# Reworked MoE routing path: router split by token block, single-comparison ranking with bf16 selection masks, and reordered ACT, DVE and PE work around the last norm

A Trainium2 kernel in raw Bass, reviewed for correctness before it was run.

## The reference

~~~python
import jax, jax.numpy as jnp
from jax import lax
import numpy as np
D_MODEL = 1024
BATCH = 1
SEQ = 256
DEPTH = 2
HEAD_DIM = 64
N_Q_HEADS = 8
N_KV_HEADS = 2
GQA_GROUP = N_Q_HEADS // N_KV_HEADS
ATTN_WIDTH = N_Q_HEADS * HEAD_DIM
KV_WIDTH = N_KV_HEADS * HEAD_DIM
WINDOW = 128
BLOCK = 128
CONV_WIDTH = D_MODEL - ATTN_WIDTH
CONV_KERNEL = 31
IN_PROJ_WIDTH = ATTN_WIDTH + 2 * KV_WIDTH + 2 * CONV_WIDTH
D_FF_DENSE = 2816
N_EXPERTS = 8
TOP_K = 2
D_FF_EXPERT = 3584
N_DENSE = (DEPTH + 1) // 2
N_MOE = DEPTH // 2
NORM_EPS = 1e-6
kernel_name = "hybrid_swa_sink_conformer_moe"
def rms_norm(x, g):
    xf = x.astype(jnp.float32)
    y = xf * lax.rsqrt(jnp.mean(xf * xf, axis=-1, keepdims=True) + NORM_EPS)
    return (y * g.astype(jnp.float32)).astype(x.dtype)
def layer_norm(x, g, b):
    xf = x.astype(jnp.float32)
    mu = jnp.mean(xf, axis=-1, keepdims=True)
    var = jnp.mean(jnp.square(xf - mu), axis=-1, keepdims=True)
    y = (xf - mu) * lax.rsqrt(var + NORM_EPS)
    return (y * g.astype(jnp.float32) + b.astype(jnp.float32)).astype(x.dtype)
def alibi_slopes():
    h = jnp.arange(1, N_Q_HEADS + 1, dtype=jnp.float32)
    return jnp.exp2(-8.0 * h / N_Q_HEADS)
def sliding_window_attention(q, k, v, sinks):
    B, S = q.shape[0], q.shape[1]
    nb = S // BLOCK
    qb = q.reshape(B, nb, BLOCK, N_KV_HEADS, GQA_GROUP, HEAD_DIM)
    def band(t):
        t = t.reshape(B, nb, BLOCK, N_KV_HEADS, HEAD_DIM)
        prev = jnp.pad(t, ((0, 0), (1, 0), (0, 0), (0, 0), (0, 0)))[:, :-1]
        return jnp.concatenate([prev, t], axis=2)
    kb, vb = band(k), band(v)
    scores = jnp.einsum('bnqkgd,bnskd->bnkgqs', qb, kb,
                        preferred_element_type=jnp.float32) * (HEAD_DIM ** -0.5)
    dist = (jnp.arange(BLOCK)[:, None] + BLOCK) - jnp.arange(2 * BLOCK)[None, :]
    valid = (dist >= 0) & (dist < WINDOW)
    first_blk_pad = (jnp.arange(nb)[:, None, None] == 0) & (jnp.arange(2 * BLOCK) < BLOCK)[None, None, :]
    valid = valid[None] & ~first_blk_pad
    slopes = alibi_slopes().reshape(N_KV_HEADS, GQA_GROUP)
    scores = scores - slopes[:, :, None, None] * dist.astype(jnp.float32)
    scores = jnp.where(valid[None, :, None, None], scores, -jnp.inf)
    sink = jnp.broadcast_to(sinks.astype(jnp.float32).reshape(N_KV_HEADS, GQA_GROUP, 1, 1),
                            scores.shape[:-1] + (1,))
    probs = jax.nn.softmax(jnp.concatenate([scores, sink], axis=-1), axis=-1)[..., :-1]
    out = jnp.einsum('bnkgqs,bnskd->bnqkgd', probs.astype(v.dtype), vb)
    return out.reshape(B, S, ATTN_WIDTH)
def conformer_conv(u, gate, w_dw, b_dw, ln_g, ln_b):
    h = u * jax.nn.sigmoid(gate)
    hp = jnp.pad(h, ((0, 0), (CONV_KERNEL - 1, 0), (0, 0)))
    h = lax.conv_general_dilated(hp, w_dw[:, None, :].astype(h.dtype), window_strides=(1,),
                                 padding='VALID', dimension_numbers=('NWC', 'WIO', 'NWC'),
                                 feature_group_count=CONV_WIDTH) + b_dw
    h = layer_norm(h, ln_g, ln_b)
    return jax.nn.silu(h)
def dense_swiglu(h, w_gate, w_up, w_down):
    return (jax.nn.silu(h @ w_gate) * (h @ w_up)) @ w_down
def moe_swiglu(h, w_router, w_gate, w_up, w_down):
    B, S, D = h.shape
    t = h.reshape(-1, D)
    logits = (t @ w_router).astype(jnp.float32)
    top_v, top_i = lax.top_k(logits, TOP_K)
    top_w = jax.nn.softmax(top_v, axis=-1)
    combine = jnp.sum(jax.nn.one_hot(top_i, N_EXPERTS, dtype=jnp.float32) * top_w[..., None], axis=1)
    out = jnp.zeros_like(t)
    for e in range(N_EXPERTS):
        y = (jax.nn.silu(t @ w_gate[e]) * (t @ w_up[e])) @ w_down[e]
        out = out + combine[:, e:e + 1].astype(t.dtype) * y
    return out.reshape(B, S, D)
def setup_inputs(seed: int = 0) -> dict:
    key = jax.random.key(seed)
    ks = jax.random.split(key, 24)
    f32 = jnp.float32
    nrm = lambda k, shape, scale: jax.random.normal(k, shape, f32) * scale
    return {
        "x": nrm(ks[0], (BATCH, SEQ, D_MODEL), 1.0),
        "attn_norm_g": 1.0 + nrm(ks[1], (DEPTH, D_MODEL), 0.02),
        "w_in": nrm(ks[2], (DEPTH, D_MODEL, IN_PROJ_WIDTH), D_MODEL ** -0.5),
        "q_norm_g": 1.0 + nrm(ks[3], (DEPTH, HEAD_DIM), 0.02),
        "k_norm_g": 1.0 + nrm(ks[4], (DEPTH, HEAD_DIM), 0.02),
        "sinks": nrm(ks[5], (DEPTH, N_Q_HEADS), 0.5),
        "conv_w": nrm(ks[6], (DEPTH, CONV_KERNEL, CONV_WIDTH), CONV_KERNEL ** -0.5),
        "conv_b": nrm(ks[7], (DEPTH, CONV_WIDTH), 0.02),
        "conv_ln_g": 1.0 + nrm(ks[8], (DEPTH, CONV_WIDTH), 0.02),
        "conv_ln_b": nrm(ks[9], (DEPTH, CONV_WIDTH), 0.02),
        "w_out": nrm(ks[10], (DEPTH, D_MODEL, D_MODEL), D_MODEL ** -0.5),
        "ffn_norm_g": 1.0 + nrm(ks[11], (DEPTH, D_MODEL), 0.02),
        "dense_w_gate": nrm(ks[12], (N_DENSE, D_MODEL, D_FF_DENSE), D_MODEL ** -0.5),
        "dense_w_up": nrm(ks[13], (N_DENSE, D_MODEL, D_FF_DENSE), D_MODEL ** -0.5),
        "dense_w_down": nrm(ks[14], (N_DENSE, D_FF_DENSE, D_MODEL), D_FF_DENSE ** -0.5),
        "w_router": nrm(ks[15], (N_MOE, D_MODEL, N_EXPERTS), D_MODEL ** -0.5),
        "moe_w_gate": nrm(ks[16], (N_MOE, N_EXPERTS, D_MODEL, D_FF_EXPERT), D_MODEL ** -0.5),
        "moe_w_up": nrm(ks[17], (N_MOE, N_EXPERTS, D_MODEL, D_FF_EXPERT), D_MODEL ** -0.5),
        "moe_w_down": nrm(ks[18], (N_MOE, N_EXPERTS, D_FF_EXPERT, D_MODEL), D_FF_EXPERT ** -0.5),
    }
def reference(x, attn_norm_g, w_in, q_norm_g, k_norm_g, sinks, conv_w, conv_b, conv_ln_g,
              conv_ln_b, w_out, ffn_norm_g, dense_w_gate, dense_w_up, dense_w_down,
              w_router, moe_w_gate, moe_w_up, moe_w_down):
    B, S, _ = x.shape
    o_k = ATTN_WIDTH
    o_v = o_k + KV_WIDTH
    o_c = o_v + KV_WIDTH
    o_g = o_c + CONV_WIDTH
    for layer in range(DEPTH):
        h = rms_norm(x, attn_norm_g[layer])
        proj = h @ w_in[layer]
        q = proj[..., :o_k].reshape(B, S, N_Q_HEADS, HEAD_DIM)
        k = proj[..., o_k:o_v].reshape(B, S, N_KV_HEADS, HEAD_DIM)
        v = proj[..., o_v:o_c].reshape(B, S, N_KV_HEADS, HEAD_DIM)
        q = rms_norm(q, q_norm_g[layer])
        k = rms_norm(k, k_norm_g[layer])
        attn_out = sliding_window_attention(q, k, v, sinks[layer])
        conv_out = conformer_conv(proj[..., o_c:o_g], proj[..., o_g:], conv_w[layer],
                                  conv_b[layer], conv_ln_g[layer], conv_ln_b[layer])
        x = x + jnp.concatenate([attn_out, conv_out], axis=-1) @ w_out[layer]
        h = rms_norm(x, ffn_norm_g[layer])
        if layer % 2 == 0:
            i = layer // 2
            x = x + dense_swiglu(h, dense_w_gate[i], dense_w_up[i], dense_w_down[i])
        else:
            i = layer // 2
            x = x + moe_swiglu(h, w_router[i], moe_w_gate[i], moe_w_up[i], moe_w_down[i])
    return x
_drawn_inputs = setup_inputs
def setup_inputs(seed=0):
    import zlib
    import numpy as np
    out = dict(_drawn_inputs(seed))
    spreads = {}
    factors = {'q_norm_g': 3.058, 'k_norm_g': 5.324, 'sinks': 2.879}
    for name, (base, spread) in spreads.items():
        noise = np.random.default_rng([zlib.crc32(name.encode()), seed]).standard_normal(out[name].shape)
        drawn = base * np.exp(spread * noise) if base else spread * noise
        out[name] = __import__('jax').numpy.asarray(drawn.astype(out[name].dtype))
    for name, factor in factors.items():
        out[name] = (out[name] * factor).astype(out[name].dtype)
    return out
~~~

## The kernel before

This version passed the check below.

Parts that the change does not touch are left out, as marked.

~~~python
from contextlib import ExitStack
import concourse.bass as bass
from concourse import mybir
F32 = mybir.dt.float32
F32R = mybir.dt.float32r
I32 = mybir.dt.int32
ALU = mybir.AluOpType
ACT = mybir.ActivationFunctionType
AX = mybir.AxisListType
P = 128
WINDOW = 128
RAW_RING = 6
PART_RING = 3
SLOT = 2048
TERMS = ((0, 0), (0, 1), (1, 0))
def hybrid_trunk(nc, x, attn_norm_g, w_in, q_norm_g, k_norm_g, sinks, conv_w, conv_b, conv_ln_g,
                 conv_ln_b, w_out, ffn_norm_g, dense_w_gate, dense_w_up, dense_w_down,
                 w_router, moe_w_gate, moe_w_up, moe_w_down, out):
    _, S, D = x.shape
    L, _, IN_W = w_in.shape
    HD = q_norm_g.shape[1]
    NH = sinks.shape[1]
    TAPS, CW = conv_w.shape[1], conv_w.shape[2]
    AW = NH * HD
    KVW = (IN_W - AW - 2 * CW) // 2
    NKV = KVW // HD
    DFF = dense_w_gate.shape[2]
    NE, EFF = moe_w_gate.shape[1], moe_w_gate.shape[3]
    NB = S // P
    KC = D // P
    CC = CW // P
    HP = NH // 2
    PAD = TAPS - 1
    QUAD = 32
    TG = (TAPS + 3) // 4
    CG = CW // QUAD
    REP = S + 4 * (TG - 1)
    T1_BANK = (0, 1, 6, 7)
    CHANNEL_SLOT = {(0, 0): 0, (0, 1): 1, (1, 0): 2, (1, 1): 6}
    Q_SLOT, KV_SLOT, OUT_SLOT = 3, 5, 7
    PROB_BANK = (0, 6, 4)
    CONV_BANK = 4
    EPS = 1e-6
    assert NB == 2 and KC == 8 and CC == 4 and HD == 64 and NKV == 2 and NH == 8 and L == 2
    FRONT_SLOTS = 11
    DG = DFF // 256
    EG = EFF // 512
    S_FRONT = [0, FRONT_SLOTS + 3 * DG]
    S_DENSE = FRONT_SLOTS
    S_MOE = S_FRONT[1] + FRONT_SLOTS
    PAIR = 6 * 2 * EG
    S_OVER = S_MOE + NE * EG * 6
    OVER = 6 * EG
    def at(i, per, const):
        return const if i is None else i * per + const
    with ExitStack() as ctx:
        def sb(name, shape, dt=F32):
            return ctx.enter_context(nc.sbuf_tensor(name, shape, dt))
        def sem(name):
            return ctx.enter_context(nc.semaphore(name))
# ... lines 61 to 71 left out
        sc0 = sb("sc0", [P, NH, P + 1])
        work_a = sb("work_a", [P, 3072])
        work_b = sb("work_b", [P, NH * (2 * P + 1)])
        warm = sb("warm", [P, 24])
        row_factor = sb("row_factor", [P, NB, 8])
        ndist = sb("ndist", [P, 2 * P])
        ident = sb("ident", [P, P])
        ones = sb("ones", [P, P])
        mean_w = sb("mean_w", [P, P])
        tri = sb("tri", [P, P])
        pcol = sb("pcol", [P, 3, L, CC])
        taps = sb("taps", [P, L, TG, CC, 4])
        mask = sb("mask", [P, QUAD])
        qkg = sb("qkg", [P, 2, L])
        sink_b = sb("sink_b", [P, L, NH])
        eps_t = sb("eps_t", [P, 1])
        ss = sb("ss", [P, 4, NB])
        rms = sb("rms", [P, 4, NB])
        rstd = sb("rstd", [P, 4, NB])
# ... lines 91 to 96 left out
        wr = sb("wr", [P, KC, QUAD])
        gcols = sb("gcols", [P, 2 * L * KC])
        iota_c = sb("iota_c", [P, P])
        tok_i = sb("tok_i", [P, NB], I32)
        slot_tok = sb("slot_tok", [P, NE], I32)
        base_e = sb("base_e", [P, NE])
        base_ei = sb("base_ei", [P, NE], I32)
        tri8 = sb("tri8", [P, NE, NE])
        lg = sb("lg", [P, NB, NE])
        cmp_a = sb("cmp_a", [P, NB, NE, 2 * NE])
        rank = sb("rank", [P, NB, NE])
        selr = sb("selr", [P, 2, NB, NE])
        sel = sb("sel", [P, NB, NE])
        possel = sb("possel", [P, NB, NE])
        pos = sb("pos", [P, NB, NE])
        counts = sb("counts", [P, NB + 1, NE])
        exp_e = sb("exp_e", [P, NE])
        list_i = sb("list_i", [P, 2, NB], I32)
        place_a = sb("place_a", [P, NB, NE])
        place_b = sb("place_b", [P, 2, NB, NE])
        place_c = sb("place_c", [P, NE + 1, NE])
        tmp8 = sb("tmp8", [P, 2, NB, NE])
# ... lines 119 to 135 left out
        ps = ctx.enter_context(nc.psum_tensor("ps", [P, 8, 512], F32))
        MAX_OVER = (2 * S) // (P + 1)
        h_dram = nc.dram_tensor("h_rows", (S, D + 8), F32, kind="Internal").ap()
        slot_dram = nc.dram_tensor("slot_tokens", (S * NE, 1), I32, kind="Internal").ap()
        y_dram = nc.dram_tensor("y_slots", ((NE - 1 + MAX_OVER) * P + 1, D), F32, kind="Internal").ap()
        zero_r = sb("zero_r", [P, P], F32R)
        CONST_LOADS = 16 * (3 + 4)
        GAIN = (0, L * KC, KC, L * KC + KC)
        DVE_CONSTS = 8
        ZERO_ROW = (NE - 1 + MAX_OVER) * P
        LAST_STEP = (NE - 1) * EG
        GATHER_AT = 3
# ... lines 148 to 163 left out
        VEC = 3 * L * CC
# ... lines 165 to 223 left out
        SECOND = ((0, 6), (6, 11), (11, 16))
# ... lines 225 to 254 left out
        prod_done = sem("prod_done")
        act_turned = sem("act_turned")
        act_high_done = sem("act_high_done")
        act_low_done = sem("act_low_done")
        hT_plain_done = sem("hT_plain_done")
        router_scaled = sem("router_scaled")
        first_high_done = sem("first_high_done")
        first_low_done = sem("first_low_done")
        first_gathered = sem("first_gathered")
        ranked = sem("ranked")
        routed = sem("routed")
        sel_done = sem("sel_done")
        shifted = sem("shifted")
        zdiff_done = sem("zdiff_done")
        onehot_done = sem("onehot_done")
        over_ready = sem("over_ready")
        z_done = sem("z_done")
        counted = sem("counted")
        gathered = sem("gathered")
# ... lines 274 to 312 left out
        VAL, GATE = AW + 2 * KVW, AW + 2 * KVW + CW
# ... lines 314 to 334 left out
        ROWS = [(b, r) for b in range(NB) for r in range(2)]
# ... lines 336 to 439 left out
        def _(pool):
# ... lines 441 to 497 left out
            def list_tokens():
                pool.wait_ge(ranked, 1)
                for r in range(2):
                    link(pool.tensor_tensor(tmp8[:, r], selr[:, r], lg[:, :, :], ALU.mult))
                add_up(top_l[:, :, :], tmp8)
                link(pool.tensor_tensor(zt[:, :], top_l[:, 1], top_l[:, 0], ALU.subtract))
                pool.tensor_tensor(zt[:, :], zt[:, :], rstd[:, 3, :], ALU.mult).then_inc(zdiff_done, 1)
                pool.wait_ge(counts_copied, 1)
                link(pool.tensor_scalar(place_a[:, :, :], counts[:, 0:NB, :], float(NE), None, ALU.mult))
# ... lines 507 to 519 left out
            def place():
# ... lines 521 to 540 left out
                for b in range(NB):
                    pool.tensor_scalar(onehot[:, b, NE - 1], iota_c[:, :], possel[:, b, NE - 1:NE], None, ALU.is_equal).then_inc(last_onehot, 1)
            def pick(rows, t):
                for r in range(2):
                    link(pool.tensor_tensor(place_b[:, r], selr[:, r], t[:, :, :], ALU.mult))
                add_up(row_f[:, :, :], place_b)
                link(pool.tensor_scalar(row_f[:, :, :], row_f[:, :, :], float(ZERO_ROW), None, ALU.add))
                link(pool.tensor_copy(rows[:, :, :], row_f[:, :, :]))
            conv(0)
            pool.wait_ge(sinks_loaded, 16 * 3)
            pool.wait_ge(gain_ready, 1)
            pool.tensor_tensor(wr[:, :, 0:NE], wr[:, :, 0:NE], gcols[:, GAIN[3]:GAIN[3] + KC].unsqueeze(2).to_broadcast([P, KC, NE]), ALU.mult).then_inc(router_scaled, 1)
            pool.wait_ge(cat_low_done, 4)
            pool.memset(cacc[:, :, :], 0.0).then_inc(pool_consts, 1)
            pool.wait_ge(pool_consts, 13)
            pool.dma_start(y_dram[ZERO_ROW:ZERO_ROW + 1, :], cacc[0:1, :, :].rearrange("p c t -> p (c t)")).then_inc(zeros_stored, 16)
            for m in range(MAX_OVER):
                pool.dma_start(y_dram[(NE - 1 + m) * P:(NE + m) * P, :], cacc[:, :, :].rearrange("p c t -> p (c t)")).then_inc(zeros_stored, 16)
            pool.wait_ge(zeros_stored, 16 * (MAX_OVER + 1))
# ... lines 560 to 566 left out
            for b in range(NB):
                pool.wait_ge(x_added, 7 + 2 * b)
                pool.dma_start(h_dram[b * P:(b + 1) * P, 0:D], xr[:, b, :]).then_inc(h_stored, 16)
            pool.wait_ge(rstd_done, 1)
            for b in range(NB):
                pool.dma_start(h_dram[b * P:(b + 1) * P, D:D + 8], row_factor[:, b, :]).then_inc(h_stored, 16)
            list_tokens()
            pool.wait_ge(h_stored, 16 * 2 * NB)
# ... lines 575 to 578 left out
            def store(m, copied):
# ... lines 580 to 582 left out
                pool.sem_inc(y_free, 1)
            def fetch_rows(rows, done, fetched):
                for n, (b, r) in enumerate(ROWS):
                    if done + n:
                        pool.wait_ge(combined, done + n)
                    pool.indirect_dma_start(out=xrows[:, :], out_offset=None, in_=y_dram[:, :],
                                            in_offset=bass.IndirectOffsetOnAxis(ap=rows[:, r, b:b + 1], axis=0)).then_inc(fetched, 16)
            fetch(1)
            place()
# ... lines 592 to 600 left out
        def _(act):
            def high(s, i=None, per=0):
                act.wait_ge(landed[s % RAW_RING], at(i, per // RAW_RING * 16, 16 * (s // RAW_RING + 1)))
                if s >= PART_RING:
                    act.wait_ge(w_used, at(i, per, s - PART_RING + 1))
                act.activation(w_part[0][:, s % PART_RING, :], raw[:, s % RAW_RING, :], ACT.Copy).then_inc(w_high_done, 1)
            def turned_high(q, ks):
                for k in ks:
                    act.wait_ge(h_turned, KC // 2 * q + turned_bank(k) + 1)
                    if k % 4 > 1:
                        act.wait_ge(hT_low_done, KC * q + k - 1)
                    act.activation(hT[0][:, k, :], turned(k), ACT.Copy,
                                   scale=gcols[:, GAIN[q] + k:GAIN[q] + k + 1]).then_inc(hT_high_done, 1)
            def opening():
# ... lines 615 to 619 left out
                for n in range(2):
                    part = slice(n * SLOT // 4, (n + 1) * SLOT // 4)
                    act.activation(w_part[0][:, 0, part], raw[:, 0, part], ACT.Copy).then_inc(half_high_done, 1)
                turned_high(0, range(2, KC // 2))
                act.wait_ge(landed[0], 16)
                act.activation(w_part[0][:, 0, SLOT // 2:SLOT], raw[:, 0, SLOT // 2:SLOT], ACT.Copy).then_inc(w_high_done, 1)
                turned_high(0, range(KC // 2, KC))
                act.wait_ge(landed[1], 16)
                act.activation(w_part[0][:, 1, 0:SLOT // 2], raw[:, 1, 0:SLOT // 2], ACT.Copy).then_inc(half_high_done, 1)
                act.activation(w_part[0][:, 1, SLOT // 2:SLOT], raw[:, 1, SLOT // 2:SLOT], ACT.Copy).then_inc(w_high_done, 1)
                act.wait_ge(x_loaded[1], 16)
                act.activation(h_td[:, 1, :], xr[:, 1, :], ACT.Square, accum_out=ss[:, 0, 1:2]).then_inc(sq_done, 1)
                act.wait_ge(sq_done, 2)
                for b in range(NB):
                    act.activation(rms[:, 0, b:b + 1], ss[:, 0, b:b + 1], ACT.Sqrt, scale=1.0 / D, bias=eps_t[:, :]).then_inc(rms_done, 1)
            def norm(q, slots, split=True):
                done = 2 + 4 * (q - 1)
                act.wait_ge(x_added, 3 * (q - 1) + 1)
                act.activation(h_td[:, 0, :], xr[:, 0, :], ACT.Square, accum_out=ss[:, q, 0:1]).then_inc(sq_done, 1)
                act.wait_ge(sq_done, done + 1)
                act.activation(rms[:, q, 0:1], ss[:, q, 0:1], ACT.Sqrt, scale=1.0 / D, bias=eps_t[:, :]).then_inc(rms_done, 1)
                if split:
                    turned_high(q, range(KC // 2))
                if not split:
                    for j in range(2):
                        act.wait_ge(h_turned, KC // 2 * q + j + 1)
                        act.activation(hT_plain[:, j:4:2, :], ps[:, j, :].rearrange("p (k t) -> p k t", k=2), ACT.Copy).then_inc(hT_plain_done, 1)
                    for j in range(2):
                        act.activation(hT_plain[:, 4 + j:8:2, 0:P], late_turned(j)[:, :, 0:P], ACT.Copy).then_inc(hT_plain_done, 1)
                act.wait_ge(x_added, 3 * (q - 1) + 2)
                act.activation(h_td[:, 1, 0:D // 2], xr[:, 1, 0:D // 2], ACT.Square, accum_out=ss[:, q, 1:2]).then_inc(sq_done, 1)
                act.wait_ge(sq_done, done + 2)
                act.activation(ss_half[:, q, 0:1], ss[:, q, 1:2], ACT.Identity, scale=1.0 / D, bias=eps_t[:, :]).then_inc(sq_done, 1)
                if split:
                    turned_high(q, range(KC // 2, KC))
                act.wait_ge(x_added, 3 * (q - 1) + 3)
                act.activation(h_td[:, 1, D // 2:D], xr[:, 1, D // 2:D], ACT.Square, accum_out=ss_half[:, q, 1:2]).then_inc(sq_done, 1)
                if not split:
                    act.wait_ge(h_turned, KC // 2 * q + 3)
                    act.activation(hT_plain[:, 4:8:2, P:S], late_turned(0)[:, :, P:S], ACT.Copy).then_inc(hT_plain_done, 1)
                act.wait_ge(sq_done, done + 4)
                act.activation(rms[:, q, 1:2], ss_half[:, q, 1:2], ACT.Sqrt, scale=1.0 / D, bias=ss_half[:, q, 0:1]).then_inc(rms_done, 1)
                for slot in slots:
                    high(slot)
            def copy_rstd(q):
                act.wait_ge(rstd_spread, q + 1)
                act.activation(row_rstd, ps[:, 7 if q == 1 else 2, 0:S], ACT.Copy).then_inc(rstd_copied, 1)
            def conv_copy(l, c):
                act.wait_ge(conv_done, CC * l + c // 2 * 2 + 2)
# ... lines 669 to 673 left out
            def front(l):
# ... lines 675 to 694 left out
                for t in range(NB):
                    act.activation(q_sq[:, t, :], ps[:, t, :], ACT.Square, scale=rstd[:, 2 * l, t:t + 1]).then_inc(qk_sq_done, 1)
                high(b + 7)
                act.wait_ge(w_used, b + KV_SLOT + 1)
                kv = ps[:, 2, :].rearrange("p (b n) -> p b n", b=NB)
                for t in range(NB):
                    act.activation(k_sq[:, t, :], kv[:, t, 0:KVW], ACT.Square, scale=rstd[:, 2 * l, t:t + 1]).then_inc(qk_sq_done, 1)
                for t in range(NB):
                    act.activation(v_sb[:, t, :], kv[:, t, KVW:2 * KVW], ACT.Copy, scale=rstd[:, 2 * l, t:t + 1]).then_inc(v_done, 1)
                act.wait_ge(qk_ss_done, 2 * l + 2)
                act.activation(qkr[:, :], qkss[:, :], ACT.Sqrt, scale=1.0 / HD, bias=eps_t[:, :]).then_inc(qk_rms_done, 1)
                high(b + 8)
                load_table(ACT.Sigmoid)
                act.wait_ge(qk_turned, 2 * l + 1)
                act.activation(kT[:, :, :], ps[:, 3, :].rearrange("p (g t) -> p g t", g=NKV), ACT.Copy, scale=qkg[:, 1, l:l + 1]).then_inc(qkT_done, 1)
                act.wait_ge(qk_turned, 2 * l + 2)
                act.activation(qT[:, :, :], ps[:, 0:2, :].rearrange("p a (j t) -> p (a j) t", j=2), ACT.Copy, scale=qkg[:, 0, l:l + 1]).then_inc(qkT_done, 1)
# ... lines 712 to 763 left out
            def expert_steps(s, n, e, experts, following, i, pers):
                per_s, per_n, per_e = pers
                for k in range(experts * EG):
# ... lines 767 to 787 left out
                    if i is None and k == LAST_STEP:
                        act.wait_ge(slot_turned, 1)
                        act.activation(slot_of[:, :, :], ps[:, 3, 0:NB * P].rearrange("p (b t) -> p b t", b=NB), ACT.Copy).then_inc(slot_copied, 1)
                    if i is None and last:
                        for hf in range(2):
                            act.wait_ge(y_half, hf + 1)
                            act.activation(y_part[0][:, hf * 512:(hf + 1) * 512], ps[:, 4 + hf, :], ACT.Copy).then_inc(y_high_done, 1)
                    elif k % EG == EG - 1:
                        x_ = e + k // EG
                        act.wait_ge(w_used, at(i, per_s, t + (2 if last else 6)))
                        act.wait_ge(y_free, at(i, per_e, x_ + 1))
                        act.activation(y_sb, ps[:, 4:6, :].rearrange("p a n -> p (a n)"), ACT.Copy).then_inc(y_copied, 1)
            for n, g in enumerate((attn_norm_g, ffn_norm_g)):
                act.dma_start(gain_rows[n * L * KC:(n + 1) * L * KC, :], g.rearrange("l (k p) -> (l k) p", p=P)).then_inc(gain_rows_loaded, 16)
# ... lines 802 to 813 left out
            act.wait_ge(prod_done, 1)
            act.activation(act_part[0][:, 0, :], prod_t, ACT.Copy).then_inc(act_high_done, 1)
            high(b + 4)
            for f in range(DG - 1):
# ... lines 818 to 821 left out
                act.activation(silu_t, silu_t, ACT.Silu).then_inc(silu_done, 1)
                high(t + 4)
                act.wait_ge(prod_done, f + 2)
                act.activation(act_part[0][:, 1 - u, :], prod_t, ACT.Copy).then_inc(act_high_done, 1)
                high(t + 5)
            front(1)
            for j in range(2):
                high(S_MOE + j)
            norm(3, (), split=False)
            act.wait_ge(routed, 1)
            act.activation(lgT, ps[:, 4, 0:S], ACT.Copy).then_inc(lgT_ready, 1)
            high(S_MOE + 2)
            load_table(ACT.Exp)
            for k in range(KC):
                act.wait_ge(first_gathered, 2 * (k // 4) + k % 2 + 1)
                if k % 4 > 1:
                    act.wait_ge(first_low_done, k - 1)
                act.activation(xg[0][:, k, 0, :], first_rows(k), ACT.Copy, scale=gcols[:, GAIN[3] + k:GAIN[3] + k + 1]).then_inc(first_high_done, 1)
            act.wait_ge(first_high_done, KC)
            act.sem_inc(xg_high_done, 2)
# ... lines 842 to 862 left out
        def _(dve):
# ... lines 864 to 868 left out
            def low(s, i=None, per=0):
                dve.wait_ge(w_high_done, at(i, per, s + 1))
                r, q = s % RAW_RING, s % PART_RING
                dve.tensor_tensor(w_part[1][:, q, :], raw[:, r, :], w_part[0][:, q, :], ALU.subtract).then_inc(w_low_done, 1)
            def low_half(s, n):
                dve.wait_ge(w_high_done, s + 1)
                part = slice(n * SLOT // 2, (n + 1) * SLOT // 2)
                dve.tensor_tensor(w_part[1][:, s % PART_RING, part], raw[:, s % RAW_RING, part], w_part[0][:, s % PART_RING, part],
                                  ALU.subtract).then_inc((second_half_low, w_low_done)[n], 1)
            def turned_low(q, ks):
                for k in ks:
                    dve.wait_ge(hT_high_done, KC * q + k + 1)
                    dve.scalar_tensor_tensor(out=hT[1][:, k, :], in0=turned(k), scalar=gcols[:, GAIN[q] + k:GAIN[q] + k + 1],
                                             in1=hT[0][:, k, :], op0=ALU.mult, op1=ALU.subtract).then_inc(hT_low_done, 1)
            def spread(q):
                for b in range(NB):
                    dve.wait_ge(rms_done, 2 * q + b + 1)
                    link(dve.reciprocal(rstd[:, q, b:b + 1], rms[:, q, b:b + 1]))
                    dve.tensor_scalar(diag[:, b, :], ident[:, :], rstd[:, q, b:b + 1], None, ALU.mult).then_inc(diag_done, 1)
            def by_row_rstd(out_, in_):
                return dve.tensor_tensor(out_, in_, row_rstd.unsqueeze(1).to_broadcast([P, 2, S]), ALU.mult)
            HALVES = [(0, slice(0, D)), (1, slice(0, D // 2)), (1, slice(D // 2, D))]
# ... lines 891 to 904 left out
            def opening():
# ... lines 906 to 908 left out
                for n in range(2):
                    part = slice(n * SLOT // 4, (n + 1) * SLOT // 4)
                    dve.wait_ge(half_high_done, n + 1)
                    dve.tensor_tensor(w_part[1][:, 0, part], raw[:, 0, part], w_part[0][:, 0, part], ALU.subtract).then_inc(half_low_done, 1)
                turned_low(0, range(2, KC // 2))
                dve.wait_ge(w_high_done, 1)
                dve.tensor_tensor(w_part[1][:, 0, SLOT // 2:SLOT], raw[:, 0, SLOT // 2:SLOT], w_part[0][:, 0, SLOT // 2:SLOT], ALU.subtract).then_inc(w_low_done, 1)
                turned_low(0, range(KC // 2, KC))
                dve.wait_ge(half_high_done, 3)
                dve.tensor_tensor(w_part[1][:, 1, 0:SLOT // 2], raw[:, 1, 0:SLOT // 2], w_part[0][:, 1, 0:SLOT // 2], ALU.subtract).then_inc(second_half_low, 1)
                low_half(1, 1)
                spread(0)
# ... lines 921 to 928 left out
                low_half(s, 1)
                low(s + 1)
            def norm_for_routing():
                add_rows(3, 0)
                add_rows(3, 1)
                low(S_MOE + 1)
                add_rows(3, 2)
                dve.wait_ge(h_turned, KC // 2 * 3 + 4)
                dve.tensor_copy(hT_plain[:, 5:8:2, P:S], late_turned(1)[:, :, P:S]).then_inc(hT_plain_done, 1)
                for b in range(NB):
                    dve.wait_ge(rms_done, 6 + b + 1)
                    link(dve.reciprocal(rstd[:, 3, b:b + 1], rms[:, 3, b:b + 1]))
                dve.tensor_copy(row_factor[:, :, :], rstd[:, 3, :].unsqueeze(2).to_broadcast([P, NB, 8])).then_inc(rstd_done, 1)
            def scale_fetched(e):
                dve.wait_ge(gain_loaded, 16)
                dve.wait_ge(rows_read, 16 * e)
                dve.scalar_tensor_tensor(out=xrows[:, :], in0=xrows[:, :], scalar=fetched_rows[:, D:D + 1],
                                         in1=gnorm[:, 1, :], op0=ALU.mult, op1=ALU.mult).then_inc(rows_scaled, 1)
            def scale_rows(n):
                for b, cols in HALVES[n:n + 1]:
                    dve.scalar_tensor_tensor(out=h_td[:, b, cols], in0=xr[:, b, cols], scalar=rstd[:, 3, b:b + 1],
                                             in1=gnorm[:, 1, cols], op0=ALU.mult, op1=ALU.mult).then_inc(h_done, 1)
            def bias_and_max(l, t):
                n = P * (t + 1)
                dve.wait_ge(pool_consts, 12)
                dve.wait_ge(scored, NB * l + t + 1)
                per_bank = 512 // n
# ... lines 956 to 964 left out
            def normalise(l, t):
# ... lines 966 to 968 left out
                dve.tensor_tensor(scores[t][:, :, 0:n], scores[t][:, :, 0:n],
                                  pinv[:, t, :].unsqueeze(2).to_broadcast([P, NH, n]), ALU.mult).then_inc(probs_done, 1)
            def front(l):
                b = S_FRONT[l]
# ... lines 973 to 1017 left out
                dve.tensor_tensor(q_n.rearrange("p b (h d) -> p b h d", d=HD), ps[:, 0:2, :].rearrange("p b (h d) -> p b h d", d=HD),
                                  qkr_b[:, :, 0:NH].unsqueeze(3).to_broadcast([P, NB, NH, HD]), ALU.mult).then_inc(qk_ready, 1)
                low(b + 8)
                scale_gate(1)
# ... lines 1022 to 1029 left out
                def attended_low(t):
                    dve.wait_ge(cat_high_done, 4 * l + t + 1)
                    dve.tensor_tensor(cat[1][:, 0:HP, t * P:(t + 1) * P], ps[:, t, :].rearrange("p (j q) -> p j q", j=HP),
                                      cat[0][:, 0:HP, t * P:(t + 1) * P], ALU.subtract).then_inc(cat_low_done, 1)
                dve.wait_ge(conv_copied, CC * (l + 1))
                dve.tensor_reduce(ln_total[0], cacc[:, :, :].rearrange("p c t -> p t c"), AX.X, ALU.add).then_inc(ln_added, 1)
                attended_low(0)
                dve.wait_ge(ln_sum, 2 * l + 1)
                dve.tensor_tensor(cacc[:, :, :], cacc[:, :, :], ps[:, 2, 0:S].unsqueeze(1).to_broadcast([P, CC, S]), ALU.subtract).then_inc(ln_step, 1)
                dve.wait_ge(ln_sq_done, l + 1)
                dve.tensor_reduce(ln_total[1], ln_sq.rearrange("p c t -> p t c"), AX.X, ALU.add).then_inc(ln_added, 1)
                attended_low(1)
                dve.wait_ge(ln_sd_done, l + 1)
                link(dve.reciprocal(ln_r, ln_sd))
                dve.tensor_tensor(cacc[:, :, :], cacc[:, :, :], ln_r.unsqueeze(1).to_broadcast([P, CC, S]), ALU.mult).then_inc(ln_step, 1)
                for c in range(0, CC, 2):
                    dve.wait_ge(cat_high_done, 4 * l + 3 + c // 2)
                    dve.tensor_tensor(cat[1][:, CC + c:CC + c + 2, :], cacc[:, c:c + 2, :], cat[0][:, CC + c:CC + c + 2, :], ALU.subtract).then_inc(cat_low_done, 1)
                low(b + 10)
            def route():
                dve.wait_ge(summed, 1)
                link(dve.tensor_copy(lg[:, :, :], ps[:, 5, 0:NB * NE].rearrange("p (b e) -> p b e", b=NB)))
                mine = lg[:, :, :].unsqueeze(3).to_broadcast([P, NB, NE, NE])
                other = lg[:, :, :].unsqueeze(2).to_broadcast([P, NB, NE, NE])
                link(dve.tensor_tensor(cmp_a[:, :, :, NE:2 * NE], other, mine, ALU.is_equal))
                dve.tensor_tensor(cmp_a[:, :, :, 0:NE], other, mine, ALU.is_gt)
                link(dve.tensor_tensor(cmp_a[:, :, :, NE:2 * NE], cmp_a[:, :, :, NE:2 * NE], tri8[:, :, :].unsqueeze(1).to_broadcast([P, NB, NE, NE]), ALU.mult))
                link(dve.tensor_reduce(rank[:, :, :], cmp_a[:, :, :, :], AX.X, ALU.add))
                link(dve.tensor_scalar(sel[:, :, :], rank[:, :, :], 2.0, None, ALU.is_lt))
                dve.sem_inc(sel_done, 1)
                for r in range(2):
                    link(dve.tensor_scalar(selr[:, r], rank[:, :, :], float(r), None, ALU.is_equal))
                dve.sem_inc(ranked, 1)
                dve.wait_ge(counted, 1)
                link(dve.scalar_tensor_tensor(out=possel[:, :, :], in0=ps[:, 4, 0:NB * NE].rearrange("p (b e) -> p b e", b=NB), scalar=1.0,
                                              in1=sel[:, :, :], op0=ALU.add, op1=ALU.mult))
                for b in range(NB):
                    dve.scalar_tensor_tensor(out=onehot[:, b, 0], in0=iota_c[:, :], scalar=possel[:, b, 0:1],
                                             in1=rstd[:, 3, b:b + 1].to_broadcast([P, P]), op0=ALU.is_equal, op1=ALU.mult).then_inc(onehot_done, 1)
                dve.wait_ge(counted, 2)
                dve.tensor_copy(counts[:, 0:NB, :], ps[:, 4, 0:NB * NE].rearrange("p (b e) -> p b e", b=NB))
                dve.tensor_copy(counts[:, NB, :], ps[:, 7, 0:NE]).then_inc(counts_copied, 1)
            def first_low():
                for k in range(KC):
                    dve.wait_ge(first_high_done, k + 1)
                    dve.scalar_tensor_tensor(out=xg[1][:, k, 0, :], in0=first_rows(k), scalar=gcols[:, GAIN[3] + k:GAIN[3] + k + 1],
                                             in1=xg[0][:, k, 0, :], op0=ALU.mult, op1=ALU.subtract).then_inc(first_low_done, 1)
                dve.wait_ge(first_low_done, KC)
                dve.sem_inc(xg_low_done, 2)
# ... lines 1079 to 1092 left out
            def gather_low(i, per, e):
                for j in range(2):
                    dve.wait_ge(xg_high_done, at(i, 2 * per, 2 * e + j + 1))
                    dst = xg[1][:, 4 * j:4 * j + 4, e % 2, :]
                    dve.tensor_tensor(dst, ps[:, (3, 6)[j], :].rearrange("p (k c) -> p k c", k=4),
                                      xg[0][:, 4 * j:4 * j + 4, e % 2, :], ALU.subtract).then_inc(xg_low_done, 1)
            def y_low(hf):
                dve.wait_ge(y_high_done, hf + 1)
                dve.tensor_tensor(y_part[1][:, hf * 512:(hf + 1) * 512], ps[:, 4 + hf, :],
                                  y_part[0][:, hf * 512:(hf + 1) * 512], ALU.subtract).then_inc(y_low_done, 1)
            def add_scattered(hf, b):
                dve.wait_ge(scattered, 2 * hf + b + 1)
                dve.scalar_tensor_tensor(out=xr[:, b, hf * 512:(hf + 1) * 512], in0=ps[:, 2 * hf + b, :], scalar=last_w[:, b:b + 1],
                                         in1=xr[:, b, hf * 512:(hf + 1) * 512], op0=ALU.mult, op1=ALU.add).then_inc(combined, 1)
            def act_low(n, k, i, per_n):
                dve.wait_ge(act_high_done, at(i, per_n, DG + n + k + 1))
                dve.tensor_tensor(act_part[1][:, k % 2, :], ps[:, 2, :], act_part[0][:, k % 2, :], ALU.subtract).then_inc(act_low_done, 1)
            def expert_steps(s, n, e, experts, following, i, pers):
                per_s, per_n, per_e = pers
# ... lines 1112 to 1224 left out
        def _(pe):
# ... lines 1226 to 1284 left out
            def front(l):
# ... lines 1286 to 1400 left out
                pe.wait_ge(ln_added, 2 * l + 2)
                mm(ps[:, 3, 0:S], mean_w[:, :], ln_total[1], True, True).then_inc(ln_sum, 1)
                pe.wait_ge(cat_low_done, 4 * l + 2)
                project(0, (1,))
# ... lines 1405 to 1423 left out
                    last = terms(ps[:, 4 + 2 * t + hf, :], a, (slice(None), f, slice(t * P, (t + 1) * P)), w, (slice(None), f, slice(hf * 512, (hf + 1) * 512)),
                                 start and f == 0, stop and f == 1)
                    if stop and (t, f, hf) == (0, 1, 1):
                        last.then_inc(block0_projected, 1)
                    if stop and (t, f, hf) == (1, 1, 0):
                        last.then_inc(half_projected, 1)
                last.then_inc(w_used, 1)
            def gather_first():
                for n in range(4):
                    for k in (4 * (n // 2) + n % 2, 4 * (n // 2) + n % 2 + 2):
                        for b in range(NB):
                            last = mm(first_rows(k), xr[:, b, k * P:(k + 1) * P], onehot[:, b, 0, :], k % 4 < 2 and b == 0, b == 1)
                    last.then_inc(first_gathered, 1)
                pe.sem_inc(gathered, 2)
            def gather(i, per, e, e_reg):
                for j in range(2):
                    for k in range(4):
                        for b in range(NB):
                            last = mm(ps[:, (3, 6)[j], k * P:(k + 1) * P], h_td[:, b, (4 * j + k) * P:(4 * j + k + 1) * P],
                                      onehot[:, b, e_reg, :], k == 0 and b == 0, b == 1)
                    last.then_inc(gathered, 1)
            def turn_rows(i, per, e):
                pe.wait_ge(rows_scaled, at(i, per, e))
                for j in range(2):
                    for k in range(4):
                        last = pe.transpose(ps[:, (3, 6)[j], k * P:(k + 1) * P], xrows[:, (4 * j + k) * P:(4 * j + k + 1) * P], ident[:, :])
                    last.then_inc(gathered, 1)
            def gate_up(s, r, i, per, arriving=False, ms=range(2)):
                for m in ms:
                    for j in range(2):
# ... lines 1454 to 1464 left out
            def down_and_scatter(t, a):
                def scatter(hf, b):
                    if b == 0:
                        pe.wait_ge(y_low_done, hf + 1)
                    mm(ps[:, 2 * hf + b, :], slot_of[:, b, :], y_part[0][:, hf * 512:(hf + 1) * 512], True)
                    mm(ps[:, 2 * hf + b, :], slot_of[:, b, :], y_part[1][:, hf * 512:(hf + 1) * 512], False, True).then_inc(scattered, 1)
                pe.wait_ge(slot_copied, 1)
                for hf in range(2):
# ... lines 1473 to 1547 left out
                    for bank in range(4, 8):
                        mm(ps[:, bank, 0:P], zero_r[:, :], zero_r[:, :], True)
                dense_down(b + 4 + 3 * f, f % 2, False, False)
            pe.wait_ge(act_low_done, DG)
            dense_down(S_FRONT[1] - 1, 0, False, True)
            front(1)
            def fill(n, bank):
                for _ in range(n):
                    mm(ps[:, bank, :], zero_r[:, :], w_part[0][:, S_MOE % PART_RING, 0:512], True, True)
            def router(i):
                pe.wait_ge(hT_plain_done, 4 * i + 2)
                for g in range(4):
                    last = mm(ps[QUAD * g:QUAD * (g + 1), 4, 0:S], wr[:, 4 * i + g, :], hT_plain[:, 4 * i + g, :], i == 0, i == 1)
                return last
            pe.wait_ge(router_scaled, 1)
            pe.wait_ge(w_low_done, S_MOE + 1)
            router(0)
            pe.wait_ge(hT_plain_done, 4)
            turn_rest(3)
            fill(2, 7)
            router(1).then_inc(routed, 1)
            fill(3, 7)
            pe.wait_ge(lgT_ready, 1)
            for t in range(NB):
                last = mm(ps[:, 5, t * NE:(t + 1) * NE], lgT[:, t * P:(t + 1) * P], mask[:, 0:NE], True, True)
            last.then_inc(summed, 1)
            fill(7, 7)
            pe.wait_ge(sel_done, 1)
            pe.wait_ge(pool_consts, 12)
            mm(ps[:, 4, 0:NE], tri[:, :], sel[:, 0, :], True, True)
            mm(ps[:, 4, NE:2 * NE], tri[:, :], sel[:, 1, :], False)
            mm(ps[:, 4, NE:2 * NE], ones[:, :], sel[:, 0, :], False, True).then_inc(counted, 1)
            mm(ps[:, 7, 0:NE], ones[:, :], sel[:, 0, :], True)
            mm(ps[:, 7, 0:NE], ones[:, :], sel[:, 1, :], False, True).then_inc(counted, 1)
            fill(3, 0)
            pe.wait_ge(onehot_done, 2)
            gather_first()
            gate_up(S_MOE, 0, None, 0, arriving=True)
            pe.wait_ge(silu_done, DG + 1)
            gate_up(S_MOE + 4, 0, None, 0, ms=(0,))
            pe.wait_ge(prod_done, DG + 1)
            turn_act()
            gate_up(S_MOE + 4, 0, None, 0, ms=(1,))
            expert_steps(S_MOE + 4, 0, 0, NE, False, None, (0, 0, 0))
            def one_pass(e, m):
                pe.wait_ge(combined, 8)
                pe.wait_ge(onehot_done, at(m, 2, 4))
                gather(m, 1, NE, e)
                pe.wait_ge(silu_done, at(m, EG, DG + NE * EG))
# ... lines 1597 to 1603 left out
_INS = ["x", "attn_norm_g", "w_in", "q_norm_g", "k_norm_g", "sinks", "conv_w", "conv_b", "conv_ln_g", "conv_ln_b", "w_out",
        "ffn_norm_g", "dense_w_gate", "dense_w_up", "dense_w_down", "w_router", "moe_w_gate", "moe_w_up", "moe_w_down"]
def kernel(**inputs):
# ... lines 1607 to 1611 left out
    for name in _INS:
        a = np.ascontiguousarray(inputs[name])
        arrays[f"in_{name}"] = a
        args.append(nc.dram_tensor(f"in_{name}", a.shape, mybir.dt.from_np(a.dtype), kind="ExternalInput").ap())
    args.append(nc.dram_tensor("out", inputs["x"].shape, F32, kind="ExternalOutput").ap())
# ... lines 1617 to 1620 left out
~~~

## The change

The change shortens the serial chain from the last residual add to the first expert gather. The router finishes token block 0 early. Block 1's second-half contribution is added straight into the logit bank, so ACT can copy `lgT` before the last sum of squares. Ranking becomes one subtract and one compare against a tiny tie threshold, and the prefix-count matmuls run on exact 0/1 bf16 operands. Work the first gather does not need (`selr`, `row_factor`) moves later, and the gather starts as soon as block 0's one-hot is ready.

~~~diff
--- before.py
+++ after.py
@@ -3,8 +3,9 @@
 from concourse import mybir
 F32 = mybir.dt.float32
 F32R = mybir.dt.float32r
 I32 = mybir.dt.int32
+BF16 = mybir.dt.bfloat16
 ALU = mybir.AluOpType
 ACT = mybir.ActivationFunctionType
 AX = mybir.AxisListType
 P = 128
@@ -77,9 +78,11 @@
         ndist = sb("ndist", [P, 2 * P])
         ident = sb("ident", [P, P])
         ones = sb("ones", [P, P])
         mean_w = sb("mean_w", [P, P])
-        tri = sb("tri", [P, P])
+        tri = sb("tri", [P, P], BF16)
+        ones_b = sb("ones_b", [P, P], BF16)
+        tie8 = sb("tie8", [P, NE, NE])
         pcol = sb("pcol", [P, 3, L, CC])
         taps = sb("taps", [P, L, TG, CC, 4])
         mask = sb("mask", [P, QUAD])
         qkg = sb("qkg", [P, 2, L])
@@ -102,12 +105,12 @@
         base_e = sb("base_e", [P, NE])
         base_ei = sb("base_ei", [P, NE], I32)
         tri8 = sb("tri8", [P, NE, NE])
         lg = sb("lg", [P, NB, NE])
-        cmp_a = sb("cmp_a", [P, NB, NE, 2 * NE])
+        cmp_a = sb("cmp_a", [P, NB, NE, NE])
         rank = sb("rank", [P, NB, NE])
         selr = sb("selr", [P, 2, NB, NE])
-        sel = sb("sel", [P, NB, NE])
+        sel = sb("sel", [P, NB, NE], BF16)
         possel = sb("possel", [P, NB, NE])
         pos = sb("pos", [P, NB, NE])
         counts = sb("counts", [P, NB + 1, NE])
         exp_e = sb("exp_e", [P, NE])
@@ -260,8 +263,9 @@
         router_scaled = sem("router_scaled")
         first_high_done = sem("first_high_done")
         first_low_done = sem("first_low_done")
         first_gathered = sem("first_gathered")
+        rank_tiles = sem("rank_tiles")
         ranked = sem("ranked")
         routed = sem("routed")
         sel_done = sem("sel_done")
         shifted = sem("shifted")
@@ -546,8 +550,10 @@
                 add_up(row_f[:, :, :], place_b)
                 link(pool.tensor_scalar(row_f[:, :, :], row_f[:, :, :], float(ZERO_ROW), None, ALU.add))
                 link(pool.tensor_copy(rows[:, :, :], row_f[:, :, :]))
             conv(0)
+            pool.memset(ones_b[:, :], 1.0).then_inc(rank_tiles, 1)
+            pool.tensor_scalar(tie8[:, :, :], tri8[:, :, :], -(2.0 ** -126), None, ALU.mult).then_inc(rank_tiles, 1)
             pool.wait_ge(sinks_loaded, 16 * 3)
             pool.wait_ge(gain_ready, 1)
             pool.tensor_tensor(wr[:, :, 0:NE], wr[:, :, 0:NE], gcols[:, GAIN[3]:GAIN[3] + KC].unsqueeze(2).to_broadcast([P, KC, NE]), ALU.mult).then_inc(router_scaled, 1)
             pool.wait_ge(cat_low_done, 4)
@@ -647,17 +653,19 @@
                     for j in range(2):
                         act.activation(hT_plain[:, 4 + j:8:2, 0:P], late_turned(j)[:, :, 0:P], ACT.Copy).then_inc(hT_plain_done, 1)
                 act.wait_ge(x_added, 3 * (q - 1) + 2)
                 act.activation(h_td[:, 1, 0:D // 2], xr[:, 1, 0:D // 2], ACT.Square, accum_out=ss[:, q, 1:2]).then_inc(sq_done, 1)
+                if not split:
+                    act.wait_ge(h_turned, KC // 2 * q + 3)
+                    act.activation(hT_plain[:, 4:8:2, P:S], late_turned(0)[:, :, P:S], ACT.Copy).then_inc(hT_plain_done, 1)
+                    act.wait_ge(routed, 1)
+                    act.activation(lgT, ps[:, 4, 0:S], ACT.Copy).then_inc(lgT_ready, 1)
                 act.wait_ge(sq_done, done + 2)
                 act.activation(ss_half[:, q, 0:1], ss[:, q, 1:2], ACT.Identity, scale=1.0 / D, bias=eps_t[:, :]).then_inc(sq_done, 1)
                 if split:
                     turned_high(q, range(KC // 2, KC))
                 act.wait_ge(x_added, 3 * (q - 1) + 3)
                 act.activation(h_td[:, 1, D // 2:D], xr[:, 1, D // 2:D], ACT.Square, accum_out=ss_half[:, q, 1:2]).then_inc(sq_done, 1)
-                if not split:
-                    act.wait_ge(h_turned, KC // 2 * q + 3)
-                    act.activation(hT_plain[:, 4:8:2, P:S], late_turned(0)[:, :, P:S], ACT.Copy).then_inc(hT_plain_done, 1)
                 act.wait_ge(sq_done, done + 4)
                 act.activation(rms[:, q, 1:2], ss_half[:, q, 1:2], ACT.Sqrt, scale=1.0 / D, bias=ss_half[:, q, 0:1]).then_inc(rms_done, 1)
                 for slot in slots:
                     high(slot)
@@ -827,10 +835,8 @@
             front(1)
             for j in range(2):
                 high(S_MOE + j)
             norm(3, (), split=False)
-            act.wait_ge(routed, 1)
-            act.activation(lgT, ps[:, 4, 0:S], ACT.Copy).then_inc(lgT_ready, 1)
             high(S_MOE + 2)
             load_table(ACT.Exp)
             for k in range(KC):
                 act.wait_ge(first_gathered, 2 * (k // 4) + k % 2 + 1)
@@ -934,12 +940,10 @@
                 low(S_MOE + 1)
                 add_rows(3, 2)
                 dve.wait_ge(h_turned, KC // 2 * 3 + 4)
                 dve.tensor_copy(hT_plain[:, 5:8:2, P:S], late_turned(1)[:, :, P:S]).then_inc(hT_plain_done, 1)
-                for b in range(NB):
-                    dve.wait_ge(rms_done, 6 + b + 1)
-                    link(dve.reciprocal(rstd[:, 3, b:b + 1], rms[:, 3, b:b + 1]))
-                dve.tensor_copy(row_factor[:, :, :], rstd[:, 3, :].unsqueeze(2).to_broadcast([P, NB, 8])).then_inc(rstd_done, 1)
+                dve.wait_ge(rms_done, 7)
+                link(dve.reciprocal(rstd[:, 3, 0:1], rms[:, 3, 0:1]))
             def scale_fetched(e):
                 dve.wait_ge(gain_loaded, 16)
                 dve.wait_ge(rows_read, 16 * e)
                 dve.scalar_tensor_tensor(out=xrows[:, :], in0=xrows[:, :], scalar=fetched_rows[:, D:D + 1],
@@ -1047,26 +1051,29 @@
                     dve.tensor_tensor(cat[1][:, CC + c:CC + c + 2, :], cacc[:, c:c + 2, :], cat[0][:, CC + c:CC + c + 2, :], ALU.subtract).then_inc(cat_low_done, 1)
                 low(b + 10)
             def route():
                 dve.wait_ge(summed, 1)
+                dve.wait_ge(rank_tiles, 2)
                 link(dve.tensor_copy(lg[:, :, :], ps[:, 5, 0:NB * NE].rearrange("p (b e) -> p b e", b=NB)))
                 mine = lg[:, :, :].unsqueeze(3).to_broadcast([P, NB, NE, NE])
                 other = lg[:, :, :].unsqueeze(2).to_broadcast([P, NB, NE, NE])
-                link(dve.tensor_tensor(cmp_a[:, :, :, NE:2 * NE], other, mine, ALU.is_equal))
-                dve.tensor_tensor(cmp_a[:, :, :, 0:NE], other, mine, ALU.is_gt)
-                link(dve.tensor_tensor(cmp_a[:, :, :, NE:2 * NE], cmp_a[:, :, :, NE:2 * NE], tri8[:, :, :].unsqueeze(1).to_broadcast([P, NB, NE, NE]), ALU.mult))
+                link(dve.tensor_tensor(cmp_a[:, :, :, :], other, mine, ALU.subtract))
+                link(dve.tensor_tensor(cmp_a[:, :, :, :], cmp_a[:, :, :, :], tie8[:, :, :].unsqueeze(1).to_broadcast([P, NB, NE, NE]), ALU.is_gt))
                 link(dve.tensor_reduce(rank[:, :, :], cmp_a[:, :, :, :], AX.X, ALU.add))
-                link(dve.tensor_scalar(sel[:, :, :], rank[:, :, :], 2.0, None, ALU.is_lt))
-                dve.sem_inc(sel_done, 1)
-                for r in range(2):
-                    link(dve.tensor_scalar(selr[:, r], rank[:, :, :], float(r), None, ALU.is_equal))
-                dve.sem_inc(ranked, 1)
+                dve.tensor_scalar(sel[:, :, :], rank[:, :, :], 2.0, None, ALU.is_lt).then_inc(sel_done, 1)
+                dve.wait_ge(rms_done, 8)
+                link(dve.reciprocal(rstd[:, 3, 1:2], rms[:, 3, 1:2]))
                 dve.wait_ge(counted, 1)
+                dve.wait_ge(sel_done, 1)
                 link(dve.scalar_tensor_tensor(out=possel[:, :, :], in0=ps[:, 4, 0:NB * NE].rearrange("p (b e) -> p b e", b=NB), scalar=1.0,
                                               in1=sel[:, :, :], op0=ALU.add, op1=ALU.mult))
                 for b in range(NB):
                     dve.scalar_tensor_tensor(out=onehot[:, b, 0], in0=iota_c[:, :], scalar=possel[:, b, 0:1],
                                              in1=rstd[:, 3, b:b + 1].to_broadcast([P, P]), op0=ALU.is_equal, op1=ALU.mult).then_inc(onehot_done, 1)
+                for r in range(2):
+                    link(dve.tensor_scalar(selr[:, r], rank[:, :, :], float(r), None, ALU.is_equal))
+                dve.sem_inc(ranked, 1)
+                dve.tensor_copy(row_factor[:, :, :], rstd[:, 3, :].unsqueeze(2).to_broadcast([P, NB, 8])).then_inc(rstd_done, 1)
                 dve.wait_ge(counted, 2)
                 dve.tensor_copy(counts[:, 0:NB, :], ps[:, 4, 0:NB * NE].rearrange("p (b e) -> p b e", b=NB))
                 dve.tensor_copy(counts[:, NB, :], ps[:, 7, 0:NE]).then_inc(counts_copied, 1)
             def first_low():
@@ -1429,10 +1436,12 @@
                         last.then_inc(half_projected, 1)
                 last.then_inc(w_used, 1)
             def gather_first():
                 for n in range(4):
-                    for k in (4 * (n // 2) + n % 2, 4 * (n // 2) + n % 2 + 2):
-                        for b in range(NB):
+                    for b in range(NB):
+                        if n == 0:
+                            pe.wait_ge(onehot_done, b + 1)
+                        for k in (4 * (n // 2) + n % 2, 4 * (n // 2) + n % 2 + 2):
                             last = mm(first_rows(k), xr[:, b, k * P:(k + 1) * P], onehot[:, b, 0, :], k % 4 < 2 and b == 0, b == 1)
                     last.then_inc(first_gathered, 1)
                 pe.sem_inc(gathered, 2)
             def gather(i, per, e, e_reg):
@@ -1553,35 +1562,37 @@
             front(1)
             def fill(n, bank):
                 for _ in range(n):
                     mm(ps[:, bank, :], zero_r[:, :], w_part[0][:, S_MOE % PART_RING, 0:512], True, True)
-            def router(i):
-                pe.wait_ge(hT_plain_done, 4 * i + 2)
+            def router(i, rows):
                 for g in range(4):
-                    last = mm(ps[QUAD * g:QUAD * (g + 1), 4, 0:S], wr[:, 4 * i + g, :], hT_plain[:, 4 * i + g, :], i == 0, i == 1)
+                    last = mm(ps[QUAD * g:QUAD * (g + 1), 4, 0:rows], wr[:, 4 * i + g, :], hT_plain[:, 4 * i + g, 0:rows], i == 0, i == 1)
                 return last
             pe.wait_ge(router_scaled, 1)
             pe.wait_ge(w_low_done, S_MOE + 1)
-            router(0)
+            pe.wait_ge(hT_plain_done, 2)
+            router(0, S)
+            turn_rest(3)
             pe.wait_ge(hT_plain_done, 4)
-            turn_rest(3)
-            fill(2, 7)
-            router(1).then_inc(routed, 1)
-            fill(3, 7)
+            router(1, P).then_inc(routed, 1)
+            fill(1, 7)
+            pe.wait_ge(hT_plain_done, 6)
+            for k in range(4, KC):
+                mm(ps[:, 5, NE:2 * NE], hT_plain[:, k, P:S], wr[:, k, 0:NE], k == 4)
             pe.wait_ge(lgT_ready, 1)
             for t in range(NB):
-                last = mm(ps[:, 5, t * NE:(t + 1) * NE], lgT[:, t * P:(t + 1) * P], mask[:, 0:NE], True, True)
+                last = mm(ps[:, 5, t * NE:(t + 1) * NE], lgT[:, t * P:(t + 1) * P], mask[:, 0:NE], False, True)
             last.then_inc(summed, 1)
-            fill(7, 7)
+            fill(5, 7)
+            pe.wait_ge(pool_consts, 12)
+            pe.wait_ge(rank_tiles, 1)
             pe.wait_ge(sel_done, 1)
-            pe.wait_ge(pool_consts, 12)
             mm(ps[:, 4, 0:NE], tri[:, :], sel[:, 0, :], True, True)
             mm(ps[:, 4, NE:2 * NE], tri[:, :], sel[:, 1, :], False)
-            mm(ps[:, 4, NE:2 * NE], ones[:, :], sel[:, 0, :], False, True).then_inc(counted, 1)
-            mm(ps[:, 7, 0:NE], ones[:, :], sel[:, 0, :], True)
-            mm(ps[:, 7, 0:NE], ones[:, :], sel[:, 1, :], False, True).then_inc(counted, 1)
-            fill(3, 0)
-            pe.wait_ge(onehot_done, 2)
+            mm(ps[:, 4, NE:2 * NE], ones_b[:, :], sel[:, 0, :], False, True).then_inc(counted, 1)
+            mm(ps[:, 7, 0:NE], ones_b[:, :], sel[:, 0, :], True)
+            mm(ps[:, 7, 0:NE], ones_b[:, :], sel[:, 1, :], False, True).then_inc(counted, 1)
+            fill(2, 0)
             gather_first()
             gate_up(S_MOE, 0, None, 0, arriving=True)
             pe.wait_ge(silu_done, DG + 1)
             gate_up(S_MOE + 4, 0, None, 0, ms=(0,))
~~~

## The check

The check is the build for the chip, then a run in the instruction-level simulator with its race detector on. The run must end, and the outputs must be finite and agree with the reference within bounds. The ways it can end:

A. it passes
B. a data race: two accesses to the same memory (SBUF, PSUM or DRAM) that nothing orders, a PSUM bank conflict among them
C. a semaphore race: a wait that different increments can meet, or an increment or clear that is not ordered with a wait and can change what the wait sees
D. deadlock or hang: instructions wait on each other for ever, whether the build finds the cycle, the simulator stops, or the run times out
E. NaN or inf turns up in an output or on the way
F. wrong values: finite, but they differ from the reference by more than the check allows
G. a read of memory that was never written or still holds another tile's data, or an access out of bounds
H. the build refuses the kernel: no space, an operand or instruction that the hardware rules do not allow, or a check of the builder such as low-precision accumulation
I. the chip stops the program with an error

## The review, before the run

**Least trusted: `turn_rest(3)` against `hT_plain_done`.** The old PE order was `router(0)`, `pe.wait_ge(hT_plain_done, 4)`, `turn_rest(3)`. The old `router(1)` had its own wait for 6, so the wait for 4 could only be protecting `turn_rest`. The new order is wait 2, `router(0, S)`, `turn_rest(3)`, then wait 4.

`hT_plain_done` counts as follows:
- Increments 1 and 2 are ACT copies of banks 0 and 1.
- Increments 3 and 4 are ACT copies of `late_turned(j)[:, :, 0:P]`.
- One more is ACT's `late_turned(0)[:, :, P:S]`.
- The last is DVE's `late_turned(1)[:, :, P:S]`. The total is 6.

*PSUM.* `late_turned(j)` is read in two slices of one token axis. Its body is not shown. By analogy with `ps[:, j, :].rearrange("p (k t) -> p k t", k=2)`, each is one bank of two k-chunks by 256 tokens. `turn_rest` therefore writes columns `P:S` of the bank whose `0:P` columns ACT reads for increments 3 and 4.

PE now knows only that ACT reached 2. `turn_rest` presumably also waits for the last `x_added`, but that comes from DVE's `add_rows(3, 2)`. DVE's only visible ACT dependency there, through `low(S_MOE + 1)`, is a `high` issued before `norm(3)`. Nothing visible orders the ACT read before the PE write. Disjoint columns do not help: the Trainium skill's page "PSUM — Partial Sum Buffer" makes bank × quadrant the unit of conflict. Router time may hide it in one run, but it is not an ordering.

*Semaphore.* DVE's increment waits for `h_turned` 16, which `turn_rest` supplies. That used to put it after PE's wait for 4. Now three ACT increments plus DVE's can make 4 before ACT's fourth copy lands, and `router(1, P)` reads that copy's `hT_plain[:, 5/7, 0:P]`. This ambiguity comes after the transposes, so the bank conflict comes first.

**tie8 on Pool.** It reads `tri8` before `pool.wait_ge(pool_consts, 13)`. Safety depends on a linked or waited Pool instruction in the hidden setup or in `conv(0)`. That is likely but not visible. DVE waits `rank_tiles` 2 for `tie8`; PE waits 1 for `ones_b`, whose memset is first.

**Accumulation in bank 5.** The `k == 4` matmul starts the bank. The `t = 0` mask matmul then finds clear bits in `0:NE` and overwrites; `t = 1` adds to `NE:2*NE`. Block 1's logits are `lgT`'s k 0–3 plus the direct k 4–7. This is correct. `hT_plain_done` 6 is the full total, so the bank is entered no earlier than before.

**Bank 4.** `router(1, P)` adds only to `0:P`; `P:S` keeps its partial sum. The tri matmuls follow `sel_done`, hence `summed`, hence `lgT_ready`. Safe.

**Ranking.** A tie gives 0 > -2^-126 where `tri8` is 1 and 0 > 0 (false) elsewhere. The threshold is a normal fp32 number. Equivalent for these logits.

**bf16.** `tri`, `ones_b` and `sel` hold 0/1 and sums are fp32, so counts are exact. The hidden builder of `tri` must accept a bf16 output, a small risk.

**DVE order.** `sel_done` is waited before `possel`. Block 1's reciprocal is linked before the one-hots. `selr` and `row_factor` follow, with `ranked` and `rstd_done` each incremented once. Safe.

**Gather.** It waits `onehot_done` 1, then 2. In each bank only the first chunk's b = 0 matmul starts; the other chunk overwrites clear bits, and b = 1 accumulates. Safe.

**Deadlock.** ACT waits `routed`, which needs increments ACT has already issued plus `turn_rest`, fed by DVE. DVE's waits for `rms_done` 7 and later 8 match ACT's order. Pool's `rstd_done` then `ranked` closes no cycle. None found.

**Space.** Extra tiles total about 512 bytes per partition; `cmp_a`, `tri` and `sel` shrink by more.

Chances: A 14%, B 47%, C 28%, D 2%, E 1%, F 3%, G 2%, H 3%, I 0%.

Forecast: B.

## The result

The version failed with a data race.

~~~text
PsumBankConflict: PSUM bank conflict (core 0): PE WRITE(ps) and the earlier Activation READ(ps) both use PSUM bank 2, partitions 0-31, and nothing orders them: the earlier instruction is Activation instruction #246 and engine PE is only synchronized with Activation instructions through #245. Two engines may not access one 2048-byte PSUM bank within the same 32-partition quadrant at the same time, reads included and whether or not their bytes overlap (here partitions 0-127 on Activation and 0-127 on PE): the bank is one single-ported RAM per partition and the hardware does not arbitrate. On trn2 the NEFF runs to completion and NRT reports TRAINIUM_NC_ERROR_TYPE_PSUM_COLLISION (NRT_EXEC_COMPLETED_WITH_ERR, code 1004), a colliding read can return corrupted data and a colliding Activation or DVE write is mostly dropped; measured for every pairing of a PE write, an Activation read or write and a DVE read or write in one block, clean across quadrants and across banks. Order the two with a semaphore wait, or put them on different banks. (neuron-cc's scheduler fences such pairs, in a pass concourse does not run; Tile serializes the accesses to each PSUM bank.)
Prior Instruction I-2132 : ACT Activation out=[dt.float32@work_a_set+1024:[[3072, 128], [512, 2], [1, 128]]] in=[dt.float32@ps_set+1024:[[4096, 128], [256, 2], [1, 128]], 0, 1, 0] func=ActivationFunctionType.Copy  update:S[hT_plain_done]++1
Current Instruction I-8411 :  PE Matmult wait:S[x_added]>=9 out=[dt.float32@ps_set+1152:[[4096, 128], [1, 128]]] in=[dt.float32@ident_set:[[128, 128], [1, 128]], dt.float32@xr_set+1536:[[2048, 128], [1, 128]]] start_tensor_calc=True stop_tensor_calc=True is_transpose=True tile_size=(128, 128) tile_position=(0, 0) 
~~~

## The repair

A later version passed the same check. Against the failing version:

~~~diff
--- before.py
+++ after.py
@@ -1565,20 +1565,20 @@
                     mm(ps[:, bank, :], zero_r[:, :], w_part[0][:, S_MOE % PART_RING, 0:512], True, True)
             def router(i, rows):
                 for g in range(4):
                     last = mm(ps[QUAD * g:QUAD * (g + 1), 4, 0:rows], wr[:, 4 * i + g, :], hT_plain[:, 4 * i + g, 0:rows], i == 0, i == 1)
                 return last
             pe.wait_ge(router_scaled, 1)
             pe.wait_ge(w_low_done, S_MOE + 1)
             pe.wait_ge(hT_plain_done, 2)
             router(0, S)
+            pe.wait_ge(hT_plain_done, 4)
             turn_rest(3)
-            pe.wait_ge(hT_plain_done, 4)
             router(1, P).then_inc(routed, 1)
             fill(1, 7)
             pe.wait_ge(hT_plain_done, 6)
             for k in range(4, KC):
                 mm(ps[:, 5, NE:2 * NE], hT_plain[:, k, P:S], wr[:, k, 0:NE], k == 4)
             pe.wait_ge(lgT_ready, 1)
             for t in range(NB):
                 last = mm(ps[:, 5, t * NE:(t + 1) * NE], lgT[:, t * P:(t + 1) * P], mask[:, 0:NE], False, True)
             last.then_inc(summed, 1)
~~~

## Why

The fault is the new order of three PE statements:

- `router(0, S)`
- `turn_rest(3)`
- `pe.wait_ge(hT_plain_done, 4)`

Before the change the wait for 4 stood ahead of `turn_rest(3)`. Afterwards PE enters `turn_rest(3)` knowing only that `hT_plain_done` has reached 2.

**The ACT side.** In `norm(3, (), split=False)` ACT makes two copies after waits on `h_turned`, which give increments 1 and 2. With no further wait it then copies `late_turned(j)[:, :, 0:P]` for j = 0 and 1, which give increments 3 and 4. The reported read starts at `ps_set+1024`. At 512 fp32 per bank that is bank 2, column 0. Its pattern `[256, 2],[1, 128]` covers columns 0–127 and 256–383. The output, `work_a_set+1024` with step 512, fits `hT_plain[:, 4:8:2, 0:P]`. So it is the j = 0 copy, increment 3.

**The PE side.** The reported write is a transpose into `ps_set+1152`, which is bank 2, columns 128–255. Its input `xr_set+1536` is block 1 (offset 1024), chunk 4 (offset 512). Its wait `x_added>=9` is 3·(3−1)+3, the last of the three residual adds. This is block 1's half of the bank whose block 0 half ACT is copying out. The bytes are disjoint, but the bank and the partitions are the same.

**The missing order.** The message says PE is synchronized with Activation through #245, and the read is #246. In code order the instruction directly before increment 3's copy is increment 2's copy. That matches the last wait printed ahead of `turn_rest(3)`, `pe.wait_ge(hT_plain_done, 2)`. The wait on `x_added` orders PE after DVE's adds; by the tool's account it carries no knowledge of #246.

**The repair.** It is one moved line: `pe.wait_ge(hT_plain_done, 4)` goes back ahead of `turn_rest(3)`. It is a cure. Apart from ACT's first four copies, `hT_plain_done` is raised by two copies. ACT's `late_turned(0)[:, :, P:S]` waits for `h_turned` 15, and DVE's `late_turned(1)[:, :, P:S]` waits for 16. ACT has already consumed 13 and 14 for increments 1 and 2, so 15 and 16 come from `turn_rest(3)`, whose body is left out above. With the wait in front, 4 can be met only by ACT's four copies, so both block 0 reads are finished before PE writes.

The same move removes a second weakness. In the failing order, three ACT increments plus DVE's could have met the 4 before ACT's fourth copy, whose output `router(1, P)` reads. The printed report does not show this; it names the bank conflict.

The repair cannot close a cycle, because the first four copies need nothing from `turn_rest(3)`. The later version passed.

**Not involved.** The bf16 tiles, `tie8` and `rank_tiles`, the single-compare ranking, the early `lgT` copy, the direct matmuls into bank 5, and the new gather order all stand unchanged in the version that passed.

**Not settled.** The evidence does not show whether the two accesses overlapped in time, or whether the j = 1 copy would have been reported next.

## On a chip

It could do harm on a chip: if ACT's copy is still running when the transpose writes bank 2, the collision error (status 1004) is raised and the copy, which feeds the router logits, can take wrong data. This rests on the Trainium skill's page "PSUM — Partial Sum Buffer", which counts accesses to one bank and quadrant as colliding even at disjoint columns. Whether they overlap in practice is not shown, since the checker reports missing order and not timing.

## The review in hindsight

The review named the fault and the letter. The deciding step was to ask what the old wait had protected: "The old `router(1)` had its own wait for 6, so the wait for 4 could only be protecting `turn_rest`." It then inferred that the two token halves share one bank, and it did not accept disjoint columns or likely timing as an order. It also ranked the semaphore ambiguity behind the bank conflict, because that ambiguity needs `h_turned` 16 from the transposes.

One closing argument is wrong, without effect on the result. On bank 5 it says "the bank is entered no earlier than before". The old first write to bank 5 stood after `pe.wait_ge(lgT_ready, 1)`. The new `k == 4` matmul stands before that wait, so the bank is entered earlier relative to ACT's copy. What does hold is the wait for 6 on `hT_plain_done`, which the review also named. That includes DVE's copy, which follows `add_rows(3, 2)` in DVE's order. The version that passed keeps these matmuls.

## What to carry to other kernels

When a wait moves past a call, ask what that call writes and which engine's reads the wait had been holding off, not only which later reads the wait feeds. Count PSUM hazards by bank and 32-partition quadrant: block 0's and block 1's columns of one bank still conflict. When several engines raise one semaphore, list every increment that could arrive before the wait; here the wait means "ACT's four copies" when it stands before the work that releases the other increments.
